# A change to a kernel

A Trainium2 kernel in Tile. Each change is traced through the code before it is run; then its result is given, and at the end why.

## The inputs

From the reference program:

~~~python
D_MODEL = 2048
BATCH = 1
SEQ = 256
DEPTH = 1
GRID_W = 64
D_MIX = D_MODEL
NH_A = 4
DH_A = D_MIX // 2 // NH_A
W_A = NH_A * DH_A
NH_B = 8
DH_B = (D_MIX - W_A) // NH_B
W_B = NH_B * DH_B
CHUNK = 64
WIN_ROWS_MAX = 8
WIN_COLS = 16
D_FF = ((8 * D_MODEL // 3 + 255) // 256) * 256
CONV_W = 3
N_MOD = 6
N_GATES = 4 * NH_A
IN_SIZES = (W_A, W_A, W_A, W_A, N_GATES, W_B, W_B, W_B)
IN_COLS = sum(IN_SIZES)
IN_SPLITS = tuple(int(s) for s in np.cumsum(IN_SIZES)[:-1])
EPS = 1e-6
kernel_name = 'hybrid_mlstm_natten_convglu_adaln_block'
_drawn_inputs = setup_inputs
def setup_inputs(seed: int = 0) -> dict:
    key = jax.random.key(seed)
    ks = jax.random.split(key, 20)
    nrm = jax.random.normal
    f32 = jnp.float32
    x = nrm(ks[0], (BATCH, SEQ, D_MODEL), f32)
    c = nrm(ks[1], (BATCH, D_MODEL), f32)
    w_ada = nrm(ks[2], (DEPTH, D_MODEL, N_MOD * D_MODEL), f32) * (0.5 * D_MODEL ** -0.5)
    b_ada = nrm(ks[3], (DEPTH, N_MOD * D_MODEL), f32) * 0.02
    g_norm1 = 1.0 + 0.02 * nrm(ks[4], (DEPTH, D_MODEL), f32)
    w_in = nrm(ks[5], (DEPTH, D_MODEL, IN_COLS), f32) * D_MODEL ** -0.5
    gk = jax.random.split(ks[6], 4)
    b_gates = jnp.concatenate([
        0.1 * nrm(gk[0], (DEPTH, NH_A), f32),
        3.0 + 0.5 * nrm(gk[1], (DEPTH, NH_A), f32),
        0.1 * nrm(gk[2], (DEPTH, NH_A), f32),
        3.0 + 0.5 * nrm(gk[3], (DEPTH, NH_A), f32),
    ], axis=-1)
    g_head_a = 1.0 + 0.02 * nrm(ks[7], (DEPTH, W_A), f32)
    rpb = 0.1 * nrm(ks[8], (DEPTH, NH_B, 2 * WIN_ROWS_MAX - 1, 2 * WIN_COLS - 1), f32)
    w_out = nrm(ks[9], (DEPTH, D_MIX, D_MODEL), f32) * D_MIX ** -0.5
    g_norm2 = 1.0 + 0.02 * nrm(ks[10], (DEPTH, D_MODEL), f32)
    w_up = nrm(ks[11], (DEPTH, D_MODEL, 2 * D_FF), f32) * D_MODEL ** -0.5
    conv_w = nrm(ks[12], (DEPTH, CONV_W, D_FF), f32) * CONV_W ** -0.5
    conv_b = 0.02 * nrm(ks[13], (DEPTH, D_FF), f32)
    w_down = nrm(ks[14], (DEPTH, D_FF, D_MODEL), f32) * D_FF ** -0.5
    g_final = 1.0 + 0.02 * nrm(ks[15], (D_MODEL,), f32)
    return {'x': x, 'c': c, 'w_ada': w_ada, 'b_ada': b_ada, 'g_norm1': g_norm1, 'w_in': w_in,
            'b_gates': b_gates, 'g_head_a': g_head_a, 'rpb': rpb, 'w_out': w_out, 'g_norm2': g_norm2,
            'w_up': w_up, 'conv_w': conv_w, 'conv_b': conv_b, 'w_down': w_down, 'g_final': g_final}
def setup_inputs(seed=0):
    import zlib
    import numpy as np
    out = dict(_drawn_inputs(seed))
    spreads = {}
    factors = {'g_norm1': 8.0,
     'g_head_a': 32.517,
     'rpb': 8.0,
     'g_norm2': 8.0,
     'conv_b': 24.079,
     'g_final': 7.602}
    for name, (base, spread) in spreads.items():
        noise = np.random.default_rng([zlib.crc32(name.encode()), seed]).standard_normal(out[name].shape)
        drawn = base * np.exp(spread * noise) if base else spread * noise
        out[name] = __import__('jax').numpy.asarray(drawn.astype(out[name].dtype))
    for name, factor in factors.items():
        out[name] = (out[name] * factor).astype(out[name].dtype)
    return out
~~~

## The kernel

This version passes the check below. Parts that the changes do not touch are left out, as marked.

~~~python
from contextlib import ExitStack
import concourse.bass as bass
import concourse.tile as tile
from concourse import mybir
from concourse._compat import with_exitstack
F32 = mybir.dt.float32
F32R = mybir.dt.float32r
AF = mybir.ActivationFunctionType
ALU = mybir.AluOpType
AX = mybir.AxisListType
PSUM = bass.MemoryType.PSUM
P = 128
D = 2048
KT = D // P
S = 256
ST = S // P
NH_A = 4
DH_A = 256
NH_B = 8
DH_B = 128
GW = 64
WIN = 16
FF = 5632
FT = FF // P
# ... lines 25 to 30 stand in the diff
CHUNK_COLS = {}
for _i, _n in enumerate(("qa", "ka", "va", "oa")):
    for _h in range(2):
        CHUNK_COLS[f"{_n}{_h}"] = _i * 1024 + _h * 512
for _i, _n in enumerate(("qb", "kb", "vb")):
    for _h in range(2):
        CHUNK_COLS[f"{_n}{_h}"] = 4112 + _i * 1024 + _h * 512
GATE_COL = 4096
CHUNK_ORDER = ("oa0", "qa0", "ka0", "va0", "oa1", "qa1", "ka1", "va1", "qb0", "kb0", "vb0", "qb1", "kb1", "vb1")
SH1, SC1, GA1, SH2, SC2, GA2 = range(6)
def splits(n, step):
    return [(a, min(a + step, n)) for a in range(0, n, step)]
def group_bounds():
    out, k = [], 0
    for g in KGROUPS:
# ... lines 46 to 73 stand in the diff
    NCOL[_n] = (_at, _at + _w)
    _at += _w
NCOLS = _at
NCONST = 7 * P + GW
@with_exitstack
def block_kernel(ctx, tc, xT_d, cols_d, bg_d, rpb_d, ada_d, win_d, wg_d, wout_d, wup_d, wdown_d, const_d, sel_d, out_d):
    nc = tc.nc
    V, A, T, G = nc.vector, nc.scalar, nc.tensor, nc.gpsimd
    cpool = ctx.enter_context(tc.tile_pool(name="cpool", bufs=1))
    ring = ctx.enter_context(tc.tile_pool(name="ring", bufs=1))
    wpool = ctx.enter_context(tc.tile_pool(name="wpool", bufs=1))
    cols = cpool.tile([P, NCOLS], F32, name="cols")
    ones = cpool.tile([P, P], F32, name="ones")
    ident = cpool.tile([P, P], F32, name="ident")
    xT = cpool.tile([P, KT, S], F32, name="xT")
# ... lines 89 to 108 stand in the diff
        wh = wpool.tile([P, PIECE], F32R, name="wh", tag="wh", bufs=WH_BUFS)[:, : nk * w].rearrange("p (a b) -> p a b", a=nk)
        wl = wpool.tile([P, PIECE], F32R, name="wl", tag="wl", bufs=WL_BUFS)[:, : nk * w].rearrange("p (a b) -> p a b", a=nk)
        A.copy(wh, wr)
        V.tensor_sub(wl, wr, wh.bitcast(F32))
        return wh, wl
    def hl_tiles():
        hh = ring.tile([P, S], F32R, name="hh", tag="hh", bufs=HH_BUFS)
        hl = ring.tile([P, S], F32R, name="hl", tag="hl", bufs=HH_BUFS)
        return hh, hl
    def mm_w(acc, wh, wl, k, h, first, last, nn=4):
        for n in range(nn):
            w_h, w_l = (w[:, k, n * P : (n + 1) * P] for w in (wh, wl))
            st = first and n % 2 == 0
            T.matmul(acc[:, n, :], w_h, h[0], start=st, stop=False, skip_group_check=True)
            T.matmul(acc[:, n, :], w_h, h[1], start=False, stop=False, skip_group_check=True)
            T.matmul(acc[:, n, :], w_l, h[0], start=False, stop=last, skip_group_check=True)
    def mm_x(acc, wh, wl, k, h, first, last):
        for t in range(ST):
            h_h, h_l = (x[:, t * P : (t + 1) * P] for x in h)
            T.matmul(acc[:, t, :], h_h, wh[:, k, :], start=first, stop=False, skip_group_check=True)
            T.matmul(acc[:, t, :], h_h, wl[:, k, :], start=False, stop=False, skip_group_check=True)
            T.matmul(acc[:, t, :], h_l, wh[:, k, :], start=False, stop=last, skip_group_check=True)
    def rsqrt(pool, out, v, shape):
        y = pool.tile(shape, F32, name="rs_y", tag="t1k", bufs=t1_bufs[0])
        q = pool.tile(shape, F32, name="rs_q", tag="t1k", bufs=t1_bufs[0])
        A.activation(y, v, AF.Ln)
        A.activation(y, y, AF.Exp, scale=-0.5)
        V.tensor_mul(q, y, y)
        V.scalar_tensor_tensor(q, q, -0.5, v, ALU.mult, ALU.mult)
        V.scalar_tensor_tensor(out, q, 1.5, y, ALU.add, ALU.mult)
    def rstd_bcast(pool, out, ss):
        v = pool.tile([P, S], F32, name="rs_v", tag="t1k", bufs=t1_bufs[0])
        V.tensor_scalar(v, ss, 1.0 / D, EPS, ALU.mult, ALU.add)
        rsqrt(pool, out, v, [P, S])
    def make_h(pool, k, part, rstd, shift):
        t = pool.tile([P, S], F32, name="h_t", tag="t1k", bufs=t1_bufs[0])
        hh, hl = hl_tiles()
        V.scalar_tensor_tensor(t, xT[:, k, :], acol[:, part, k : k + 1], rstd, ALU.mult, ALU.mult)
# ... lines 147 to 186 stand in the diff
        def load(self, steps, over):
            self.run()
            self.steps, self.i, self.over, self.t = steps, 0, max(1, over), 0
        def tick(self):
            self.t += 1
            while self.i < len(self.steps) and self.i < self.t * len(self.steps) / self.over:
                self.steps[self.i]()
                self.i += 1
        def run(self):
            while self.i < len(self.steps):
                self.steps[self.i]()
# ... lines 198 to 204 stand in the diff
    accp = pstack.enter_context(tc.tile_pool(name="accp", bufs=2, space=PSUM))
    psp = pstack.enter_context(tc.tile_pool(name="psp", bufs=4, space=PSUM))
    def ps():
        return psp.tile([P, 512], F32, name="ps", tag="ps")
    maskw = ppool.tile([P, 2, 3, P], F32, name="maskw")
    nmask = ppool.tile([P, GW], F32, name="nmask")
    sel = ppool.tile([4, 4, P], F32, name="sel")
    triU = ppool.tile([P, P], F32, name="triU")
    triL = ppool.tile([P, P], F32, name="triL")
    nc.sync.dma_start(cols, cols_d)
    nc.scalar.dma_start(ident, const_d[:, 0:P])
    nc.scalar.dma_start(maskw, const_d[:, P : 7 * P].rearrange("p (d b c) -> p d b c", d=2, b=3))
    nc.scalar.dma_start(nmask, const_d[:, 7 * P : 7 * P + GW])
    nc.scalar.dma_start(sel, sel_d)
    V.memset(ones, 1.0)
    V.tensor_scalar(triU, maskw[:, 0, 0, :], 0.0, None, ALU.is_equal)
    V.tensor_scalar(triL, maskw[:, 1, 0, :], 0.0, None, ALU.is_equal)
    A.activation(small, col("c"), AF.Exp, scale=-1.0)
# ... lines 223 to 228 stand in the diff
    def sumsq_steps():
        ssb = ps()
        for k in range(KT):
            sq = apool.tile([P, S], F32, name="sq", tag="t1k", bufs=t1_bufs[0])
            A.activation(sq, xT[:, k, :], AF.Square)
# ... lines 234 to 242 stand in the diff
    nc.sync.dma_start(wg, wg_d)
    wgh = ppool.tile([P, KT, 16], F32R, name="wgh")
    wgl = ppool.tile([P, KT, 16], F32R, name="wgl")
    A.copy(wgh, wg)
    V.tensor_sub(wgl, wg, wgh.bitcast(F32))
    btab = ppool.tile([P, NH_B, 6, GW], F32, name="btab")
    def load_bias():
        rev = apool.tile([P, P], F32, name="rev", tag="t1k", bufs=t1_bufs[0])
        nc.sync.dma_start(rev, const_d[:, 7 * P + GW : 8 * P + GW])
        for h in range(NH_B):
            raw = wpool.tile([P, PIECE], F32, name="wr", tag="wr", bufs=WR_BUFS)[:, : 6 * GW]
            for rl in range(2):
                src = bass.AP(rpb_d.tensor, (h * 15 + 5 - rl) * 127, [[1, GW], [127, 6], [1, GW]])
                nc.sync.dma_start(raw[rl * GW : (rl + 1) * GW].rearrange("p (a b) -> p a b", b=GW), src)
            tp = ps()
            T.matmul(tp[:, : 6 * GW], rev, raw, start=True, stop=True)
            V.tensor_tensor(btab[:, h], tp[:, : 6 * GW].rearrange("p (a b) -> p a b", b=GW), nmask.unsqueeze(1).to_broadcast([P, 6, GW]), ALU.add)
    res = {}
    for n in ("qb", "kb", "qa", "ka", "oa"):
        res[n] = ppool.tile([P, 8, S], F32, name=f"r_{n}")
    res["vb"] = ppool.tile([P, ST, 1024], F32, name="r_vb")
    res["va"] = ppool.tile([P, ST, NH_A, DH_A + 1], F32, name="r_va")
    gat = ppool.tile([P, ST, 16], F32, name="gat")
    V.memset(res["va"][:, :, :, DH_A : DH_A + 1], 1.0)
    mix = [None] * KT
    def natten(h):
        qT, kT, vb = res["qb"], res["kb"], res["vb"]
        scp = ps()
        for t in range(ST):
            T.matmul(scp[:, t * S : (t + 1) * S], qT[:, h, t * P : (t + 1) * P], kT[:, h, :], start=True, stop=True)
        s = apool.tile([P, ST, S], F32, name="n_s", tag="t2k", bufs=2)
        mx = apool.tile([P, ST], F32, name="n_mx", tag="n_mx", bufs=2)
# ... lines 275 to 288 stand in the diff
                T.transpose(tp[:, u * S + t * P : u * S + (t + 1) * P], s[:, t, u * P : (u + 1) * P], ident)
        pT = apool.tile([P, ST, S], F32, name="n_pT", tag="t2kT", bufs=2)
        A.copy(pT, tp.rearrange("p (a b) -> p a b", a=ST))
        av = ps()
        for u in range(ST):
            T.matmul(av[:, :S], vb[:, u, h * DH_B : (h + 1) * DH_B], pT[:, u, :], start=u == 0, stop=u == ST - 1)
        hh, hl = hl_tiles()
        A.copy(hh, av[:, :S])
        V.tensor_sub(hl, av[:, :S], hh.bitcast(F32))
        mix[8 + h] = (hh, hl)
    gst = {}
    def mlstm_gates():
        lf = ppool.tile([P, ST, 2, 4], F32, name="g_lf")
        t1 = ppool.tile([P, ST, 2, 4], F32, name="g_t1")
        gi = ppool.tile([P, ST, 2, 4], F32, name="g_gi")
        fc = ppool.tile([P, ST, 2, 4], F32, name="g_fc")
        enm = ppool.tile([P, ST, 2, 4], F32, name="g_enm")
        mr = ppool.tile([4, 2, S], F32, name="g_mr")
        gv = gat.rearrange("p t (d w h) -> p t d w h", d=2, w=2)
        for t in range(ST):
            V.tensor_add(gat[:, t], gat[:, t], bgb)
            V.scalar_tensor_tensor(t1[:, t], gv[:, t, :, 1, :], -1.0, gv[:, t, :, 1, :], ALU.mult, ALU.min)
        A.activation(t1, t1, AF.Exp)
        A.activation(t1, t1, AF.Ln, bias=1.0)
        for t in range(ST):
            V.scalar_tensor_tensor(lf[:, t], gv[:, t, :, 1, :], 0.0, t1[:, t], ALU.min, ALU.subtract)
        fp = ps()
        for t in range(ST):
            for d in range(2):
# ... lines 318 to 320 left out
                T.matmul(o, tri, lf[:, t, d, :], start=True, stop=not far)
                if far:
                    T.matmul(o, ones, lf[:, 1 - t, d, :], start=False, stop=True)
        V.tensor_copy(fc.rearrange("p t d h -> p (t d h)"), fp[:, :16])
        for t in range(ST):
            V.tensor_sub(gi[:, t], gv[:, t, :, 0, :], fc[:, t])
        gp = ps()
        for d in range(2):
            for t in range(ST):
                T.transpose(gp[0:4, d * S + t * P : d * S + (t + 1) * P], gi[:, t, d, :], ident)
        V.tensor_copy(mr.rearrange("p d s -> p (d s)"), gp[0:4, :])
        fwd = mr[:, 0, :]
        for j in range(8):
            s = 1 << j
            to = mr[:, 0, :] if j == 7 else apool.tile([4, S], F32, name="g_mf", tag="t1k", bufs=t1_bufs[0])
            A.copy(to[:, 0:s], fwd[:, 0:s])
# ... lines 337 to 339 left out
        mp = ps()
        for t in range(ST):
            for d in range(2):
                T.transpose(mp[:, t * 8 + d * 4 : t * 8 + d * 4 + 4], mr[:, d, t * P : (t + 1) * P], ident[0:4, 0:4])
        V.tensor_add(enm.rearrange("p t d h -> p (t d h)"), fc.rearrange("p t d h -> p (t d h)"), mp[:, :16])
        A.activation(enm, enm, AF.Exp, scale=-1.0)
        gst.update(gi=gi, enm=enm, mr=mr)
    hbuf = {}
    def mlstm(h):
        qT, kT, va = res["qa"], res["ka"], res["va"]
        gi, enm, mr = gst["gi"], gst["enm"], gst["mr"]
        sp = ps()
        for u in range(ST):
            for k in range(2):
                T.matmul(sp[:, u * S : (u + 1) * S], kT[:, 2 * h + k, u * P : (u + 1) * P], qT[:, 2 * h + k, :], start=k == 0, stop=k == 1)
        at = []
        for d in range(2):
            mb = ps()
            wide = (0, 256) if d == 0 else (128, 384)
            T.matmul(mb[:, wide[0] : wide[1]], sel[:, h, :], mr[:, d, :], start=True, stop=True)
            rest, t = ((256, 384), 1) if d == 0 else ((0, 128), 0)
            T.matmul(mb[:, rest[0] : rest[1]], sel[:, h, :], mr[:, d, t * P : (t + 1) * P], start=True, stop=True)
            e = apool.tile([P, 3 * P], F32, name="m_e", tag="m_e", bufs=3)
# ... lines 363 to 366 left out
            for lo, hi, u in sv:
                A.activation(e[:, lo:hi], e[:, lo:hi], AF.Exp, scale=-1.0, bias=gi[:, u, d, h : h + 1])
            for lo, hi, u in sv:
                src = sp[:, u * S + (0 if u == 0 else (P if d == 0 else 0)) :][:, : hi - lo]
                V.scalar_tensor_tensor(a[:, lo:hi], src, DH_A ** -0.5, e[:, lo:hi], ALU.mult, ALU.mult)
            at.append(a)
        hs = apool.tile([P, ST, DH_A], F32, name="m_h", tag="t2k", bufs=2)
        ss = apool.tile([P, ST], F32, name="m_ss", tag="m_ss", bufs=2)
        for t in range(ST):
            nums = []
            for d in range(2):
                nu = ps()
                if d == 0:
                    blocks = [(0, 0)] if t == 0 else [(1, 0), (2, 1)]
                else:
                    blocks = [(0, 0), (1, 1)] if t == 0 else [(2, 1)]
                for i, (b, u) in enumerate(blocks):
                    T.matmul(nu[:, : DH_A + 1], at[d][:, b * P : (b + 1) * P], va[:, u, h, :], start=i == 0, stop=i == len(blocks) - 1)
                nums.append(nu)
            r = apool.tile([P, 2], F32, name="m_r", tag="m_r", bufs=4)
            for d in range(2):
                den = nums[d][:, DH_A : DH_A + 1]
                V.scalar_tensor_tensor(r[:, d : d + 1], den, -1.0, enm[:, t, d, h : h + 1], ALU.mult, ALU.max)
                V.tensor_tensor(r[:, d : d + 1], den, r[:, d : d + 1], ALU.max)
            V.reciprocal(r, r)
            A.activation(hs[:, t, :], nums[0][:, :DH_A], AF.Copy, scale=r[:, 0:1])
            V.scalar_tensor_tensor(hs[:, t, :], nums[1][:, :DH_A], r[:, 1:2], hs[:, t, :], ALU.mult, ALU.add)
            sq = apool.tile([P, S], F32, name="sq", tag="t1k", bufs=t1_bufs[0])
            A.activation(sq, hs[:, t, :], AF.Square, accum_out=ss[:, t : t + 1])
        V.tensor_scalar(ss, ss, 1.0 / DH_A, EPS, ALU.mult, ALU.add)
        rstd = apool.tile([P, ST], F32, name="m_rs", tag="m_rs", bufs=2)
        y = apool.tile([P, ST], F32, name="m_y", tag="m_y", bufs=2)
        q = apool.tile([P, ST], F32, name="m_q", tag="m_q", bufs=2)
        A.activation(y, ss, AF.Ln)
        A.activation(y, y, AF.Exp, scale=-0.5)
        V.tensor_mul(q, y, y)
        V.scalar_tensor_tensor(q, q, -0.5, ss, ALU.mult, ALU.mult)
        V.scalar_tensor_tensor(rstd, q, 1.5, y, ALU.add, ALU.mult)
        for t in range(ST):
            V.tensor_scalar(hs[:, t, :], hs[:, t, :], rstd[:, t : t + 1], None, ALU.mult)
        tp = ps()
# ... lines 408 to 416 stand in the diff
            k = 2 * h + e
            m = apool.tile([P, S], F32, name="m_m", tag="t1k", bufs=t1_bufs[0])
            V.scalar_tensor_tensor(m, hbuf[h][:, e, :], cols[:, g0 + k : g0 + k + 1], res["oa"][:, k, :], ALU.mult, ALU.mult)
            hh, hl = hl_tiles()
            A.copy(hh, m)
            V.tensor_sub(hl, m, hh.bitcast(F32))
            mix[k] = (hh, hl)
    def sigmoid_oa(i):
        o = res["oa"][:, 4 * i : 4 * i + 4, :]
        A.activation(o, o, AF.Exp, scale=-1.0)
        V.tensor_scalar(o, o, 1.0, None, ALU.add)
        V.reciprocal(o, o)
    bounds = group_bounds()
    hT = [None] * KT
    for gi, (k0, k1) in enumerate(bounds):
        last_g = gi == len(bounds) - 1
        pump.run()
        for k in range(k0, k1):
# ... lines 435 to 445 stand in the diff
                h_h, h_l = (x[:, t * P : (t + 1) * P] for x in hT[k])
                o = gp[:, t * 16 : (t + 1) * 16]
                T.matmul(o, h_h, wgh[:, k, :], start=k == k0, stop=False)
                T.matmul(o, h_h, wgl[:, k, :], start=False, stop=False)
                T.matmul(o, h_l, wgh[:, k, :], start=False, stop=k == k1 - 1)
        gf = gat.rearrange("p a b -> p (a b)")
        if gi == 0:
            V.tensor_copy(gf, gp[:, :32])
        else:
            V.tensor_add(gf, gf, gp[:, :32])
        if last_g:
            mlstm_gates()
        if gi == len(bounds) - 2:
            load_bias()
        for c in CHUNK_ORDER:
            n, i = c[:2], int(c[2])
            acc = accp.tile([P, 1024], F32, name="acc", tag="acc")
            xform = n in ("va", "vb")
            av = acc.rearrange("p (a b) -> p a b", b=512 if xform else S)
            for a, b in splits(k1 - k0, 2):
                wh, wl = fetch_split("win", b - a, CH)
                for k in range(a, b):
                    (mm_x if xform else mm_w)(av, wh, wl, k - a, hT[k0 + k], k == 0, k == k1 - k0 - 1)
                pump.tick()
            if n == "va":
                pairs = [(res["va"][:, t, 2 * i : 2 * i + 2, 0:DH_A], av[:, t, :].rearrange("p (h e) -> p h e", h=2)) for t in range(ST)]
            elif n == "vb":
# ... lines 473 to 475 left out
            for o, s in pairs:
                if gi == 0:
                    A.copy(o, s)
# ... lines 479 to 493 left out
    ss2 = ps()
    done_n = []
    def wout_part(acc, ks, first, last):
        for a in range(0, len(ks), 2):
            wh, wl = fetch_split("wout", 2, CH)
            for j in range(2):
                k = ks[a + j]
                mm_w(acc, wh, wl, j, mix[k], first and a + j == 0, last and a + j == len(ks) - 1)
            pump.tick()
    def wout_close(acc, c):
        for n in range(4):
            j = 4 * c + n
            V.scalar_tensor_tensor(xT[:, j, :], acc[:, n, :], modc[:, GA1, j : j + 1], xT[:, j, :], ALU.mult, ALU.add)
            sq = apool.tile([P, S], F32, name="sq", tag="t1k", bufs=t1_bufs[0])
            A.activation(sq, xT[:, j, :], AF.Square)
            T.matmul(ss2[:, :S], ones, sq, start=j == 0, stop=j == KT - 1)
    KA, KB = list(range(8)), list(range(8, 16))
    acc0, acc1 = (accp.tile([P, 4, S], F32, name=f"acc_o{i}", tag="acc") for i in range(2))
    wout_part(acc0, KA, True, False)
    wout_part(acc1, KA, True, False)
    wout_part(acc0, KB, False, True)
    wout_part(acc1, KB, False, True)
    pump.run()
    wout_close(acc0, 0)
    wout_close(acc1, 1)
    for c in (2, 3):
        acc = accp.tile([P, 4, S], F32, name="acc_o", tag="acc")
        wout_part(acc, KA + KB, True, True)
        wout_close(acc, c)
    rstd2 = cpool.tile([P, S], F32, name="rstd2")
    rstd_bcast(apool, rstd2, ss2[:, :S])
    dummy = cpool.tile([P, 1], F32, name="dummy")
    A.activation(dummy, rstd2[:, 0:1], AF.Gelu)
    pstack.close()
    t1_bufs[0] = T1_BUFS[1]
    upool = ctx.enter_context(tc.tile_pool(name="upool", bufs=1))
    accu = ctx.enter_context(tc.tile_pool(name="accu", bufs=3, space=PSUM))
    psu = ctx.enter_context(tc.tile_pool(name="psu", bufs=1, space=PSUM))
# ... lines 532 to 538 stand in the diff
    for c in range(NU):
        accs = []
        for half in range(2):
            acc = accu.tile([P, 4, S], F32, name="acc_u", tag="acc_u")
            accs.append(acc)
            for a in range(0, KT, 2):
                wh, wl = fetch_split("wup", 2, CH)
                for k in range(2):
                    mm_w(acc, wh, wl, k, h2[a + k], a + k == 0, a + k == KT - 1)
                if c > 0:
                    pump.tick()
            if half == 0:
                gs = []
                for n in range(4):
                    j = 4 * c + n
                    g = upool.tile([P, S], F32, name="g_c", tag="t1k", bufs=t1_bufs[0])
                    w0, w1, w2 = (cols[:, cw0 + i * FT + j : cw0 + i * FT + j + 1] for i in range(3))
                    A.activation(g, acc[:, n, :], AF.Identity, scale=w1, bias=cols[:, cb0 + j : cb0 + j + 1])
                    V.scalar_tensor_tensor(g[:, 1:S], acc[:, n, 0 : S - 1], w0, g[:, 1:S], ALU.mult, ALU.add)
                    V.scalar_tensor_tensor(g[:, 0 : S - 1], acc[:, n, 1:S], w2, g[:, 0 : S - 1], ALU.mult, ALU.add)
                    A.activation(g, g, AF.Gelu)
                    gs.append(g)
        for n in range(4):
            j = 4 * c + n
            V.tensor_mul(gs[n], gs[n], accs[1][:, n, :])
            A.copy(aTh[:, j, :], gs[n])
            V.tensor_sub(aTl[:, j, :], gs[n], aTh[:, j, :].bitcast(F32))
    pump.run()
    A.activation(dummy, dummy, AF.Exp)
    ss3 = psu.tile([P, 512], F32, name="ss3", tag="ps3", bufs=1)
    for c in range(4):
        acc = accu.tile([P, 4, S], F32, name="acc_d", tag="acc_u")
        for a in range(0, FT, 2):
            wh, wl = fetch_split("wdown", 2, CH)
            for k in range(2):
                j = a + k
                mm_w(acc, wh, wl, k, (aTh[:, j, :], aTl[:, j, :]), j == 0, j == FT - 1)
        for n in range(4):
            j = 4 * c + n
            V.scalar_tensor_tensor(xT[:, j, :], acc[:, n, :], modc[:, GA2, j : j + 1], xT[:, j, :], ALU.mult, ALU.add)
            sq = upool.tile([P, S], F32, name="sq_u", tag="t1k", bufs=t1_bufs[0])
            A.activation(sq, xT[:, j, :], AF.Square)
            T.matmul(ss3[:, :S], ones, sq, start=j == 0, stop=j == KT - 1)
    rstd3 = cpool.tile([P, S], F32, name="rstd3")
    rstd_bcast(upool, rstd3, ss3[:, :S])
    gf0 = NCOL["gf"][0]
    for j in range(KT):
        V.scalar_tensor_tensor(xT[:, j, :], xT[:, j, :], cols[:, gf0 + j : gf0 + j + 1], rstd3, ALU.mult, ALU.mult)
        if j % 4 == 3:
            nc.sync.dma_start(out_d[:, j - 3 : j + 1, :], xT[:, j - 3 : j + 1, :])
T1_BUFS = (5, 9)
WR_BUFS = 6
WH_BUFS = 3
WL_BUFS = 3
HH_BUFS = 16
LATE = 20
def tiles(w, rows, c0, c1):
    return w[rows[0] * P : rows[1] * P, c0:c1].reshape(rows[1] - rows[0], P, c1 - c0).transpose(1, 0, 2).ravel()
def lay_out(inputs):
    import numpy as np
    x, c = inputs["x"], inputs["c"]
# ... lines 600 to 611 stand in the diff
            c0 = CHUNK_COLS[n]
            for a, b in splits(k1 - k0, 2):
                win.append(tiles(w_in, (k0 + a, k0 + b), c0, c0 + CH))
    wout = []
    for n, halves in ((0, (0,)), (1, (0,)), (0, (1,)), (1, (1,)), (2, (0, 1)), (3, (0, 1))):
        for half in halves:
            for k in range(half * 8, half * 8 + 8, 2):
                wout.append(tiles(w_out, (k, k + 2), n * CH, (n + 1) * CH))
    wup = []
    for n in range(FF // CH):
        for base in (FF, 0):
            for k in range(0, KT, 2):
                wup.append(tiles(w_up, (k, k + 2), base + n * CH, base + (n + 1) * CH))
    wdown = []
    for n in range(4):
        for k in range(0, FT, 2):
            wdown.append(tiles(w_down, (k, k + 2), n * CH, (n + 1) * CH))
    cols = np.concatenate(
        [columns(v) for v in (c[0], inputs["g_norm1"][0], inputs["g_norm2"][0], inputs["g_final"], inputs["b_ada"][0])]
        + [columns(inputs["conv_w"][0][i]) for i in range(3)]
        + [columns(inputs["conv_b"][0]), columns(inputs["g_head_a"][0])],
        axis=1,
    )
    rpb = np.zeros((NH_B, 15, 127), np.float32)
    rpb[:, :, 48:79] = inputs["rpb"][0]
    s = np.arange(P)
    const = np.zeros((P, P + NCONST), np.float32)
    const[:, 0:P] = np.eye(P)
    for d, off in enumerate((s[:, None] > s[None, :], s[:, None] < s[None, :])):
        for b in (0, 2):
            const[:, (1 + 3 * d + b) * P : (2 + 3 * d + b) * P] = np.where(off, BIG, 0.0)
    cc = np.arange(GW)
# ... lines 644 to 650 stand in the diff
    return {
        "xT": np.ascontiguousarray(x[0].T.reshape(KT, P, S).transpose(1, 0, 2)),
        "cols": np.ascontiguousarray(cols),
        "bg": np.ascontiguousarray(inputs["b_gates"].reshape(1, 16)),
        "rpb": rpb,
        "ada": cat(ada),
        "win": cat(win),
        "wg": np.ascontiguousarray(w_in[:, GATE_COL : GATE_COL + 16].reshape(KT, P, 16).transpose(1, 0, 2)),
        "wout": cat(wout),
        "wup": cat(wup),
        "wdown": cat(wdown),
        "const": const,
        "sel": sel,
    }
def kernel(**inputs):
    import numpy as _np
    import concourse.bacc as _bacc
    import concourse.tile as _tile
    from concourse.bass_utils import run_bass_kernel_spmd as _run
    inputs = {n: _np.asarray(a) for n, a in inputs.items()}
    laid = lay_out(inputs)
    nc = _bacc.Bacc("TRN2", target_bir_lowering=False, num_devices=1)
    arrays, args = {}, []
    for n, a in laid.items():
        arrays[f"in_{n}"] = a
        args.append(nc.dram_tensor(f"in_{n}", a.shape, F32, kind="ExternalInput").ap())
    args.append(nc.dram_tensor("out_0", (P, KT, S), F32, kind="ExternalOutput").ap())
# ... lines 678 to 682 left out
~~~

## The check

Each version is built for the chip and then run in the instruction-level simulator with its race detector on. The run must end, and the outputs must be finite and agree with the reference within bounds. A version can fail by a data race, a semaphore race, a deadlock, NaN or inf, wrong values, a read of memory that it has not written, or a refusal by the build. The simulator fills memory that was never written with NaN and refuses most reads of bytes that still belong to an earlier tile. Tile gives a tile its slot at its first write; tiles of one tag take their slots in the order in which the code first writes them, while other ready work may be reordered; a deadlock over slots is found when the kernel is built.

## Change 1, to the kernel above

~~~diff
--- before.py
+++ after.py
@@ -25,6 +25,8 @@
 EPS = 1e-6
 BIG = 1e30
 KGROUPS = (2, 3, 5, 6)
+K_EARLY = 12
+MODES = {"in0": "p", "in1": "pd", "in2": "d", "in3": "d", "ga1": "d", "up_a": "d", "up_b": "p", "ga2": "d"}
 CH = 512
 ADA_W = 1024
 PIECE = 1024
@@ -46,28 +48,32 @@
         out.append((k, k + g))
         k += g
     return out
-def ada_blocks():
-    first = []
-    for k0, k1 in group_bounds():
-        cols = []
-        for k in range(k0, k1):
-            cols += [(SC1, k), (SH1, k)]
-        n = -(-len(cols) // (ADA_W // P))
-        per = -(-len(cols) // n)
-        first.append([cols[a:b] for a, b in splits(len(cols), per)])
-    later = []
-    for k in range(0, KT, ADA_W // P // 2):
-        cols = []
-        for j in range(k, k + ADA_W // P // 2):
-            cols += [(SC2, j), (SH2, j)]
-        later.append(cols)
-    gates1 = [[(GA1, k) for k in range(a, b)] for a, b in splits(KT, ADA_W // P)]
-    gates2 = [[(GA2, k) for k in range(a, b)] for a, b in splits(KT, ADA_W // P)]
-    return first, later, gates1, gates2
-def ada_pieces(block):
-    w = len(block) * P
-    nk = max(1, PIECE // w)
-    return splits(KT, nk)
+def sections():
+    out = {}
+    for g, (k0, k1) in enumerate(group_bounds()):
+        out[f"in{g}"] = [(p, k) for k in range(k0, k1) for p in (SC1, SH1)]
+    out["ga1"] = [(GA1, k) for k in range(KT)]
+    out["up_a"] = [(p, k) for k in range(K_EARLY) for p in (SC2, SH2)]
+    out["up_b"] = [(p, k) for k in range(K_EARLY, KT) for p in (SC2, SH2)]
+    out["ga2"] = [(GA2, k) for k in range(KT)]
+    return out
+def ada_plan():
+    plan, at = {}, 0
+    for name, todo in sections().items():
+        modes, i, blocks = MODES[name], 0, []
+        while todo:
+            mode = modes[min(i, len(modes) - 1)]
+            i += 1
+            n = min(len(todo), 4 if mode == "p" else ADA_W // P)
+            cols, todo = todo[:n], todo[n:]
+            nk = max(1, PIECE // (n * P))
+            pieces = []
+            for k0, k1 in splits(KT, nk):
+                pieces.append((k0, k1, at))
+                at += P * n * P * (k1 - k0)
+            blocks.append((mode, cols, pieces))
+        plan[name] = blocks
+    return plan
 NCOL = {}
 _at = 0
 for _n, _w in (("c", 16), ("g1", 16), ("g2", 16), ("gf", 16), ("bada", 96), ("cw", 3 * FT), ("cb", FT), ("gh", 8)):
@@ -89,20 +95,22 @@
     modc = cpool.tile([P, 6, KT], F32, name="modc")
     acol = cpool.tile([P, 2, KT], F32, name="acol")
     sc = cpool.tile([P, KT], F32, name="sc")
+    cpad = cpool.tile([P, KT, 32], F32, name="cpad")
     small = cpool.tile([P, KT], F32, name="small")
     def col(name):
         a, b = NCOL[name]
         return cols[:, a:b]
-    flat_at = {"ada": 0, "win": 0, "wout": 0, "wup": 0, "wdown": 0}
-    flat_src = {"ada": ada_d, "win": win_d, "wout": wout_d, "wup": wup_d, "wdown": wdown_d}
+    flat_at = {"win": 0, "wout": 0, "wup": 0, "wdown": 0}
+    flat_src = {"win": win_d, "wout": wout_d, "wup": wup_d, "wdown": wdown_d}
     def fetch(src, shape):
-        n = 1
-        for s in shape:
-            n *= s
-        t = wpool.tile([P, PIECE], F32, name="wr", tag="wr", bufs=WR_BUFS)
+        n = shape[0] * shape[1]
         a = flat_at[src]
         flat_at[src] = a + P * n
-        nc.sync.dma_start(t[:, :n], flat_src[src][a : a + P * n].rearrange("(p n) -> p n", p=P))
+        return fetch_at(flat_src[src], a, shape)
+    def fetch_at(src, a, shape):
+        n = shape[0] * shape[1]
+        t = wpool.tile([P, PIECE], F32, name="wr", tag="wr", bufs=WR_BUFS)
+        nc.sync.dma_start(t[:, :n], src[a : a + P * n].rearrange("(p n) -> p n", p=P))
         return t[:, :n].rearrange("p (a b) -> p a b", a=shape[0])
     def fetch_split(src, nk, w):
         wr = fetch(src, (nk, w))
@@ -147,40 +155,58 @@
         A.activation(hh, t, AF.Identity, bias=modc[:, shift, k : k + 1])
         V.scalar_tensor_tensor(hl, t, modc[:, shift, k : k + 1], hh.bitcast(F32), ALU.add, ALU.subtract)
         return hh, hl
-    def ada_steps(block, psum, finish):
-        w = len(block) * P
+    def ada_block(block, psum):
+        mode, todo, pieces = block
+        w = len(todo) * P
         state = {}
-        def piece(k0, k1):
-            wr = fetch("ada", (k1 - k0, w))
-            if k0 == 0:
-                state["acc"] = wpool.tile([P, ADA_W], F32, name="aacc", tag="aacc", bufs=2)
-            acc = state["acc"][:, :w]
-            for k in range(k0, k1):
-                if k == 0:
-                    V.tensor_scalar(acc, wr[:, 0, :], sc[:, 0:1], None, ALU.mult)
-                else:
-                    V.scalar_tensor_tensor(acc, wr[:, k - k0, :], sc[:, k : k + 1], acc, ALU.mult, ALU.add)
+        def piece(k0, k1, at):
+            wr = fetch_at(ada_d, at, (k1 - k0, w))
+            if mode == "p":
+                if k0 == 0:
+                    state["acc"] = psum.tile([P, 512], F32, name="ps_ada", tag="ps")
+                for k in range(k0, k1):
+                    j = 32 * (k % 4)
+                    T.matmul(state["acc"][j : j + 32, :w], cpad[:, k, :], wr[:, k - k0, :], start=k < 4, stop=k >= KT - 4)
+            else:
+                if k0 == 0:
+                    state["acc"] = wpool.tile([P, ADA_W], F32, name="aacc", tag="aacc", bufs=1)
+                acc = state["acc"][:, :w]
+                for k in range(k0, k1):
+                    if k == 0:
+                        V.tensor_scalar(acc, wr[:, 0, :], sc[:, 0:1], None, ALU.mult)
+                    else:
+                        V.scalar_tensor_tensor(acc, wr[:, k - k0, :], sc[:, k : k + 1], acc, ALU.mult, ALU.add)
         def close():
             acc = state["acc"]
-            for a, b in splits(len(block), 4):
+            if mode == "p":
+                acc = wpool.tile([P, 512], F32, name="aacp", tag="aacp", bufs=1)
+                A.copy(acc[:, :w], state["acc"][:, :w])
+            for a, b in splits(len(todo), 4):
                 tp = psum.tile([P, 512], F32, name="ps", tag="ps")
                 for i in range(a, b):
                     T.transpose(tp[:, (i - a) * P : (i - a + 1) * P], acc[:, i * P : (i + 1) * P], ident)
                 for i in range(a, b):
-                    part, k = block[i]
-                    junk = wpool.tile([P, P], F32, name="junk", tag="junk", bufs=2)
+                    part, k = todo[i]
+                    junk = wpool.tile([P, P], F32, name="junk", tag="junk", bufs=1)
                     A.activation(junk, tp[:, (i - a) * P : (i - a + 1) * P], AF.Identity, accum_out=modc[:, part, k : k + 1])
-            for part in sorted({p for p, _ in block}):
-                ks = [k for p, k in block if p == part]
+            for part in sorted({p for p, _ in todo}):
+                ks = [k for p, k in todo if p == part]
                 k0, k1 = ks[0], ks[-1] + 1
                 b0 = NCOL["bada"][0] + part * KT
                 V.tensor_add(modc[:, part, k0:k1], modc[:, part, k0:k1], cols[:, b0 + k0 : b0 + k1])
                 if part in (SC1, SC2):
                     g = col("g1") if part == SC1 else col("g2")
                     V.scalar_tensor_tensor(acol[:, 0 if part == SC1 else 1, k0:k1], modc[:, part, k0:k1], 1.0, g[:, k0:k1], ALU.add, ALU.mult)
-        steps = [(lambda a=a, b=b: piece(a, b)) for a, b in ada_pieces(block)]
-        steps.append(close)
-        return steps
+        return [lambda q=q: piece(*q) for q in pieces] + [close]
+    def ada_steps(names, psum):
+        chains = {"p": [], "d": []}
+        for name in names:
+            for block in plan[name]:
+                chains[block[0]] += ada_block(block, psum)
+        both = []
+        for chain in chains.values():
+            both += [((i + 1) / len(chain), s) for i, s in enumerate(chain)]
+        return [s for _, s in sorted(both, key=lambda v: v[0])]
     class Pump:
         def __init__(self):
             self.steps, self.i = [], 0
@@ -198,7 +224,7 @@
                 self.i += 1
     t1_bufs = [T1_BUFS[0]]
     pump = Pump()
-    first_b, later_b, gates1_b, gates2_b = ada_blocks()
+    plan = ada_plan()
     pstack = ctx.enter_context(ExitStack())
     ppool = pstack.enter_context(tc.tile_pool(name="ppool", bufs=1))
     apool = pstack.enter_context(tc.tile_pool(name="apool", bufs=1))
@@ -223,6 +249,8 @@
     V.tensor_scalar(small, small, 1.0, None, ALU.add)
     V.reciprocal(small, small)
     V.tensor_mul(sc, small, col("c"))
+    V.memset(cpad, 0.0)
+    V.tensor_copy(cpad[:, :, 0:1], sc.unsqueeze(2))
     for a in range(0, KT, 4):
         nc.sync.dma_start(xT[:, a : a + 4, :], xT_d[:, a : a + 4, :])
     rstd1 = ppool.tile([P, S], F32, name="rstd1")
@@ -234,9 +262,8 @@
             T.matmul(ssb[:, :S], ones, sq, start=k == 0, stop=k == KT - 1)
         rstd_bcast(apool, rstd1, ssb[:, :S])
     sumsq_steps()
-    for b in first_b[0]:
-        for s in ada_steps(b, psp, None):
-            s()
+    for s in ada_steps(["in0"], psp):
+        s()
     bgb = ppool.tile([P, 16], F32, name="bgb")
     nc.scalar.dma_start(bgb, bg_d.to_broadcast([P, 16]))
     wg = wpool.tile([P, PIECE], F32, name="wr", tag="wr", bufs=WR_BUFS)[:, : KT * 16].rearrange("p (a b) -> p a b", b=16)
@@ -275,14 +302,14 @@
         sm = apool.tile([P, ST], F32, name="n_sm", tag="n_sm", bufs=2)
         for t in range(ST):
             j = 2 - 2 * t
-            V.scalar_tensor_tensor(s[:, t, :], scp[:, t * S : (t + 1) * S], DH_B ** -0.5,
-                                   btab[:, h, j : j + 4, :].rearrange("p a b -> p (a b)"), ALU.mult, ALU.add)
-        V.tensor_reduce(mx, s, AX.X, ALU.max, negate=True)
+            V.tensor_tensor_reduce(s[:, t, :], scp[:, t * S : (t + 1) * S], btab[:, h, j : j + 4, :].rearrange("p a b -> p (a b)"),
+                                   DH_B ** -0.5, -3e38, ALU.add, ALU.max, mx[:, t : t + 1])
+        V.tensor_scalar(mx, mx, -1.0, None, ALU.mult)
         for t in range(ST):
             A.activation(s[:, t, :], s[:, t, :], AF.Exp, bias=mx[:, t : t + 1], accum_out=sm[:, t : t + 1])
         V.reciprocal(sm, sm)
         for t in range(ST):
-            V.tensor_scalar(s[:, t, :], s[:, t, :], sm[:, t : t + 1], None, ALU.mult)
+            A.activation(s[:, t, :], s[:, t, :], AF.Copy, scale=sm[:, t : t + 1])
         tp = ps()
         for u in range(ST):
             for t in range(ST):
@@ -408,9 +435,7 @@
         for e in range(2):
             for t in range(ST):
                 T.transpose(tp[:, e * S + t * P : e * S + (t + 1) * P], hs[:, t, e * P : (e + 1) * P], ident)
-        hT = apool.tile([P, 2, S], F32, name="m_hT", tag="t2kT", bufs=2)
-        V.tensor_copy(hT, tp.rearrange("p (a b) -> p a b", a=2))
-        hbuf[h] = hT
+        hbuf[h] = tp.rearrange("p (a b) -> p a b", a=2)
     def mlstm_out(h):
         g0 = NCOL["gh"][0]
         for e in range(2):
@@ -435,11 +460,9 @@
             hT[k] = make_h(apool, k, 0, rstd1, SH1)
         npc = len(CHUNK_ORDER) * len(splits(k1 - k0, 2))
         if not last_g:
-            steps = [s for b in first_b[gi + 1] for s in ada_steps(b, psp, None)]
-            pump.load(steps, npc)
+            pump.load(ada_steps([f"in{gi + 1}"], psp), npc)
         else:
-            steps = [s for b in later_b + gates1_b for s in ada_steps(b, psp, None)]
-            pump.load(steps, npc + LATE)
+            pump.load(ada_steps(["ga1", "up_a"], psp), npc + LATE)
         gp = ps()
         for t in range(ST):
             for k in range(k0, k1):
@@ -532,7 +555,7 @@
     h2 = [make_h(upool, k, 1, rstd2, SH2) for k in range(KT)]
     aTh = upool.tile([P, FT, S], F32R, name="aTh")
     aTl = upool.tile([P, FT, S], F32R, name="aTl")
-    steps = [s for b in gates2_b for s in ada_steps(b, psu, None)]
+    steps = ada_steps(["ga2"], psu)
     NU = FF // CH
     pump.load(steps, NU * 16 - 16)
     cw0, cb0 = NCOL["cw"][0], NCOL["cb"][0]
@@ -600,12 +623,12 @@
     w_ada, w_in, w_out, w_up, w_down = (inputs[n][0] for n in ("w_ada", "w_in", "w_out", "w_up", "w_down"))
     def columns(v):
         return v.reshape(-1, P).T
-    first, later, gates1, gates2 = ada_blocks()
     ada = []
-    for b in [b for g in first for b in g] + later + gates1 + gates2:
-        blk = np.concatenate([w_ada[:, (p * KT + k) * P : (p * KT + k + 1) * P] for p, k in b], axis=1)
-        for k0, k1 in ada_pieces(b):
-            ada.append(tiles(blk, (k0, k1), 0, blk.shape[1]))
+    for blocks in ada_plan().values():
+        for _, todo, pieces in blocks:
+            blk = np.concatenate([w_ada[:, (p * KT + k) * P : (p * KT + k + 1) * P] for p, k in todo], axis=1)
+            for k0, k1, _ in pieces:
+                ada.append(tiles(blk, (k0, k1), 0, blk.shape[1]))
     win = []
     for k0, k1 in group_bounds():
         for n in CHUNK_ORDER:
@@ -644,7 +667,7 @@
     start = np.clip(cc - WIN // 2, 0, GW - WIN)[:, None]
     ok = (cc[None, :] >= start) & (cc[None, :] < start + WIN)
     const[:, 7 * P : 7 * P + GW] = np.tile(np.where(ok, 0.0, -BIG), (2, 1))
-    const[s, 7 * P + GW + (s // GW) * GW + GW - 1 - s % GW] = 1.0
+    const[s, 7 * P + GW + (s // GW) * GW + GW - 1 - s % GW] = DH_B ** 0.5
     sel = np.zeros((4, 4, P), np.float32)
     sel[np.arange(4), np.arange(4)] = 1.0
     cat = lambda ps: np.ascontiguousarray(np.concatenate(ps))
~~~

### Trace

**Step 1. The diff by hunk.**
- Constants: `K_EARLY = 12` and `MODES` are added.
- `sections()` and `ada_plan()` replace `ada_blocks` and `ada_pieces`. There are eight sections: in0 to in3, ga1, up_a, up_b, ga2.
- `cpad` [P,16,32] F32 joins cpool. `fetch_at` takes explicit offsets into `ada_d`.
- `ada_block` gains a TensorE mode "p" (PSUM tag `ps`, new SBUF tag `aacp`). `aacc` and `junk` drop to bufs=1. `ada_steps(names, psum)` merges two chains.
- `cpad` is zeroed and column 0 is filled from `sc`.
- Callers: `["in0"]`, `[f"in{gi + 1}"]`, `["ga1", "up_a"]`, `["ga2"]`.
- natten: `tensor_tensor_reduce` with `mx` as accumulator, a separate negation, normalisation on ScalarE.
- mlstm: `hbuf[h]` is now a view of PSUM tile `tp`.
- `lay_out` iterates over the plan. The reversal matrix holds `DH_B ** 0.5`.

**Step 2. Do offsets and host layout agree?** Section in0 has k 0..1, so 4 columns and mode "p". Then n=4, w=512, nk=1024//512=2, giving pieces (0,2),(2,4)...(14,16). Each advances `at` by 128*4*128*2 = 131072. The host emits `tiles(blk, (k0, k1), 0, 512)`, which is 2*128*512 = 131072. Section in1 has 6 columns: 4 in "p", then 2 in "d" with w=256 and nk=4. Section in2 has 10: 8 plus 2. Section in3 has 12: 8 plus 4. For n=8, nk=1 and `at` grows by 131072. Both sides walk the same dict in the same order, and the kernel uses absolute offsets, so a skipped section would shift nothing. The addressing agrees.

**Step 3. Is the "p" matmul right?** The write is `state["acc"][j : j + 32, :w]` with j = 32*(k%4), from `cpad[:, k, :]` (M=32) and w ≤ 512, which is one bank. k=0,1,2,3 have start=True, each in a different quadrant. The Trainium skill's PSUM page gives the zero region as bank × quadrants written, so k=1's start leaves quadrant 0 alone. k=4 adds to quadrant 0; k=12..15 stop. All 128 partitions are written. `cpad` columns 1..31 are zero by `V.memset(cpad, 0.0)`, so rows other than 0, 32, 64 and 96 hold zeros. Transposing and summing along the free dimension adds the four partial sums. The start partitions are legal and all four use the full row range, so they are column tiles, not row tiles in one bank. The values are right.

**Step 4. Who writes `cpad` and `sc` before use?** `V.tensor_mul(sc, small, col("c"))`, then the memset, then `V.tensor_copy(cpad[:, :, 0:1], sc.unsqueeze(2))`; the shapes are [P,16,1] on both sides. `ada_steps(["in0"], psp)` follows. Tile orders these.

**Step 5. Can the single `aacc` or `aacp` deadlock?** Within a chain, blocks are concatenated as pieces then close. The sort key rises inside a chain and the sort is stable, so block 2's first piece follows block 1's close. Only one "d" accumulator is live. `aacp` is written and consumed inside one close. In in1 a "p" block holds one of four `ps` slots for a while; beside it are `gp` and one `tp`, which makes three. ga2 is "d", so `psu` with its one `ps` bank sees only `tp`.

**Step 6. Space.** cpad adds 2048 bytes per partition and aacp 2048. aacc saves 4096 and junk 512. The sum shrinks.

**Step 7. natten.** Operands: `scp` is PSUM and `btab` is SBUF, so one PSUM input. With scale s = 128^-0.5 applied after the add, the value is (qk + b')·s. `btab` is now 128^0.5·rpb + nmask, so this gives qk·s + rpb + nmask·s. The masked value is about -8.8e28, above the initial -3e38, and its exponential is 0. `mx` gets the scaled maximum and is then multiplied by -1.0. Both `mx` columns are written for t=0,1. `AF.Copy` with a [P,1] scale is already used for `hs`. This is algebraically equal to the old form. The argument order of the new call cannot be confirmed from printed lines.

**Step 8. `hbuf` in PSUM.** `mlstm_out` reads `hbuf[h][:, e, :]` by VectorE with `cols` and `oa` in SBUF, again one PSUM input. The tile keeps a `ps` slot until `mlstm_out(h)`. mlstm needs `sp` plus one `mb`, later two `nu`, then `tp`; with one or even two slots held, the remaining two suffice for those pairs. The calls themselves are in left-out lines 479 to 493, so how many heads are held at once stays open.

**Step 9. Is every column of `modc` and `acol` produced before it is read?** Among the readers after the mixer is `h2 = [make_h(upool, k, 1, rstd2, SH2) for k in range(KT)]`, k = 0..15. Each reads `acol[:, 1, k]` and `modc[:, SH2, k]`. The writers are `close()` of blocks holding (SC2,k),(SH2,k).
- up_a: `range(K_EARLY)` gives k = 0..11, 24 columns in three blocks. It is loaded with `["ga1", "up_a"]` and finished by `pump.run()` after wout_part. k=0 and k=11 are covered.
- up_b: `range(K_EARLY, KT)` gives k = 12..15, 8 columns in two "p" blocks. It needs a caller naming "up_b".

The callers in the diff name in0, in1..in3, ga1, up_a and ga2. Between the ga1/up_a load and `h2` the printed lines hold only `pump.run()`, `wout_close`, the rstd2 chain, the dummy Gelu and the pool switch. The left-out lines 479 to 493 are unchanged from the passing version, where neither the name nor the two-argument `ada_steps` existed, so they cannot run it. The old code's `later_b` covered all of KT; the new one drops four k.

**Step 10. Does anything else fill those bytes?** `modc` and `acol` are allocated in cpool with bufs=1 and never memset in the printed lines. `accum_out=modc[:, part, k : k + 1]` is the only writer of SH2 columns, and the STT in close() the only writer of `acol[:, 1, ...]`. So at k=12 the instruction `V.scalar_tensor_tensor(t, xT[:, k, :], acol[:, part, k : k + 1], rstd, ...)` takes a scalar never written. The simulator's fill there is NaN.

**Step 11. Weighing.** The certain fault, on every schedule, is the read of `acol[:, 1, 12]` and then `modc[:, SH2, 12]` in h2, since section up_b is planned and laid out but never executed. The slot question over `hbuf` and the new reduce call are only possible faults, though either would be met at build. The forecast is a read of memory that was never written.

Verdict before the run: it reads memory that it has not written, or goes out of bounds (chance of passing: 3 in 100).

### Result

The version read memory that it had not written, or went out of bounds.

~~~text
RuntimeError: Attempt to read data for sbuf tensor acol_69 (id: 11) accessed memory that's uninitialized
~~~

## Trying a fix

Step 9 found this fault. The message names acol_69, the tile `acol` that `make_h` reads for `h2`; it prints no column. Section up_b, k = 12 to 15, has no caller, so `acol[:, 1, 12]` and `modc[:, SH2, 12]` onward stay unwritten.

~~~diff
--- before.py
+++ after.py
@@ -540,8 +540,10 @@
     wout_close(acc0, 0)
     wout_close(acc1, 1)
+    pump.load(ada_steps(["up_b"], psp), 16)
     for c in (2, 3):
         acc = accp.tile([P, 4, S], F32, name="acc_o", tag="acc")
         wout_part(acc, KA + KB, True, True)
         wout_close(acc, c)
+    pump.run()
     rstd2 = cpool.tile([P, S], F32, name="rstd2")
     rstd_bcast(apool, rstd2, ss2[:, :S])
~~~

The two up_b blocks make 18 steps, spread over the 16 ticks of the last two output chunks, and `pump.run()` finishes any rest before `h2`. At most `ss2`, one accumulator and one `tp` hold `ps` slots, three of four, after the mixer's own tiles are done. No tag is added. What remains is a second fault that this one hid, such as wrong values from the new reduce call in `natten`. Chance of passing: 88 in 100.

The patched version passed the check.

The run confirms that executing `up_b` ahead of `h2` cures the fault, that the slots suffice and that no second fault shows; it was not run on a chip. Sixteen ticks already take all 18 steps, so the added `pump.run()` finds no rest. In the code's order all of `up_b` now precedes `h2`, though only k = 12 to 15 need it. Loading it later, ahead of those k, is another place.

## Why change 1 failed

The rule, that a read such as this one of `acol` needs an earlier write, comes from the message; the missing writer comes from the code. Before the change `later_b` covered all of `KT` and was run. `lay_out` shipping a section's data executes nothing. A chip would be harmed too: four of the sixteen `h2` tiles would be built from leftover SBUF bytes. That is not run.

The trace in hindsight. The forecast was right. Step 9 decided it by matching section names to callers, and step 10 found the first read.

Step 9 is false where "the printed lines hold only `pump.run()`, `wout_close`", the rstd2 chain, the dummy Gelu and the pool switch. The gate matmuls, `mlstm_gates()`, the `load_bias()` call, the `CHUNK_ORDER` loop and the `wout_part` calls stand there as well; none loads `up_b`.

Step 10 is false in calling `accum_out` "the only writer of SH2 columns": `V.tensor_add(modc[:, part, k0:k1], ...)` writes them too, also inside `close()`.

Step 8 left open how many heads hold a slot, which rests on left-out calls. The failing version already reached the simulator, so the build found no slot deadlock. The patched version passed with the reduce call doubted in step 7 unchanged, so its values are within the check's bounds. Step 11's "either would be met at build" holds for a refused call, but an argument order that gave wrong values would show only in the run.

To carry over. When a change splits precomputed work into named sections, match every planned name to a call that executes it before the first read of its columns; the host laying out its data is no evidence that the kernel runs it.
